# A change to a kernel

A Trainium2 kernel in raw Bass. Each change is traced through the code before it is run; then its result is given, and at the end why.

## The inputs

From the reference program:

~~~python
D_MODEL = 1024
BATCH = 1
SEQ = 512
DEPTH = 2
N_HEADS = 16
N_KV_GROUPS = 2
HEADS_PER_GROUP = N_HEADS // N_KV_GROUPS
HEAD_DIM = 64
N_KV_PARTS = 6
N_BRANCH = 3
L_CMP = 32
STRIDE_CMP = 16
L_SLC = 64
N_SEL = 16
WINDOW = 512
Q_CHUNK = 64
CONV_WIDTH = 31
FFN_HIDDEN = -(-(8 * D_MODEL) // (3 * 256)) * 256
EPS = 1e-6
NEG = -1e30
FORCE = 1e9
CHUNK = 64
N_MEM = 256
A_GROUPS = 4
A_GROUP_DIM = 128
A_WIDTH = A_GROUPS * A_GROUP_DIM
A_BLOCK = 128
FOX_HEADS = 8
FOX_HEAD_DIM = 64
FOX_WIDTH = FOX_HEADS * FOX_HEAD_DIM
Q_BLOCK = 128
POOL_WINDOWS = (2, 4, 8, 16)
POOL_GROUP_DIM = 128
POOL_WIDTH = len(POOL_WINDOWS) * POOL_GROUP_DIM
CONV_WIDTH_2 = 512
CONV_K = 3
MIX_WIDTH = 1024
EVEN_IN = 2 * A_WIDTH + 3 * FOX_WIDTH + FOX_HEADS
ODD_IN = POOL_WIDTH + 3 * CONV_WIDTH_2
XA_HEADS = 4
XA_HEAD_DIM = 128
XA_WIDTH = XA_HEADS * XA_HEAD_DIM
D_FF = -(-(8 * D_MODEL) // (3 * 256)) * 256
N_EVEN = (DEPTH + 1) // 2
N_ODD = DEPTH // 2
_drawn_inputs = setup_inputs
def setup_inputs(seed=0):
    out = dict(first_inputs(seed))
    for name, value in second_inputs(seed + 1).items():
        if name != "x":
            out[name + "_2"] = value
    return out
def setup_inputs(seed=0):
    import zlib
    import numpy as np
    out = dict(_drawn_inputs(seed))
    spreads = {}
    factors = {'a_ln_b': 2.719,
     'cmp_pos_k': 8.0,
     'b_norm': 3.994,
     'g_xa_2': 8.0,
     'g_mem_2': 5.565,
     'xa_gq_2': 8.0,
     'xa_gk_2': 8.0,
     'e_g_qn_2': 6.368,
     'e_g_kn_2': 5.733,
     'o_s_pool_2': 3.029}
    for name, (base, spread) in spreads.items():
        noise = np.random.default_rng([zlib.crc32(name.encode()), seed]).standard_normal(out[name].shape)
        drawn = base * np.exp(spread * noise) if base else spread * noise
        out[name] = __import__('jax').numpy.asarray(drawn.astype(out[name].dtype))
    for name, factor in factors.items():
        out[name] = (out[name] * factor).astype(out[name].dtype)
    return out
~~~

## The kernel

This version passes the check below. Parts that the changes do not touch are left out, as marked.

~~~python
from contextlib import ExitStack
import numpy as np
import concourse.bass as bass
from concourse import mybir
F32 = mybir.dt.float32
FR = mybir.dt.float32r
ALU = mybir.AluOpType
ACT = mybir.ActivationFunctionType
AXX = mybir.AxisListType.X
P = 128
S = 512
NT = S // P
D = 1024
KD = D // P
F = 2816
KF = F // P
# ... lines 17 to 19 left out
XAH = 4
# ... lines 21 to 31 left out
SLOTS = 4
PANEL = 1024
ARENA = 88
RING_BANKS = 4
# ... lines 36 to 50 left out
    def __init__(self, sem):
        self.sem, self.total = sem, 0
# ... lines 53 to 56 left out
def after(eng, signal, value):
    if isinstance(value, int) and value <= 0:
        return
    eng.wait_ge(signal.sem, value)
# ... lines 61 to 68 left out
class Core:
# ... lines 70 to 74 left out
        self.wh = self.place("wh", [P, SLOTS, PANEL], FR)
        self.wl = self.place("wl", [P, SLOTS, PANEL], FR)
        self.xh_at = self.at
        self.xh = self.place("xh", [P, KD, S], FR)
        self.xl_at = self.at
        self.xl = self.place("xl", [P, KD, S], FR)
# ... lines 81 to 99 left out
        self.psum = ctx.enter_context(nc.psum_tensor("psum", [P, 8, S], F32))
        self.landed = [Signal(ctx.enter_context(nc.semaphore(f"landed{i}"))) for i in range(SLOTS)]
        self.weights_high = self.flag("weights_high")
        self.weights_split = self.flag("weights_split")
        self.panels_used = self.flag("panels_used")
        self.banks_freed = self.flag("banks_freed")
# ... lines 106 to 119 left out
    def flag(self, name):
        if name not in self.flags:
            self.flags[name] = Signal(self.ctx.enter_context(self.nc.semaphore(name)))
        return self.flags[name]
    def col(self, name, i=0):
        return self.cols[:, bass.ds(AT[name] + i, 1)]
# ... lines 126 to 132 left out
        slot = n0 % SLOTS
# ... lines 134 to 136 left out
        slot = n0 % SLOTS
# ... lines 138 to 141 left out
    def split_low(self, dve, n0, lap, n):
        slot = n0 % SLOTS
# ... lines 144 to 147 left out
    def ahead(self, split, eng, base, j, i, per):
# ... lines 149 to 155 left out
def three(nc, out, ah, al, bh, bl, start, stop):
    nc.tensor.matmul(out, ah, bh, start=start, stop=False)
    nc.tensor.matmul(out, ah, bl, start=False, stop=False)
    return nc.tensor.matmul(out, al, bh, start=False, stop=stop)
# ... lines 160 to 164 left out
    def scalar(self, act):
        pass
    def vector(self, dve):
        pass
    def tensor(self, pe):
        pass
class Load(Stage):
    def __init__(self, c):
        self.c = c
        self.cols_in = c.flag("cols_in")
        c.x_in = [c.flag(f"x_in{q}") for q in range(KD // 2)]
        self.eps_set = c.flag("eps_set")
        self.gains_merged = c.flag("gains_merged")
# ... lines 178 to 188 left out
    def scalar(self, act):
        act.sem_inc(self.c.weights_high.sem, SLOTS)
        act.wait_ge(self.cols_in.sem, 16)
        act.wait_ge(self.eps_set.sem, 1)
    def vector(self, dve):
        dve.sem_inc(self.c.weights_split.sem, SLOTS)
        dve.sem_inc(self.c.banks_freed.sem, RING_BANKS)
        dve.wait_ge(self.cols_in.sem, 16)
        cols = self.c.cols
        fn, mix, both = (slice(AT[n], AT[n] + KD) for n in ("final_norm", "g_mix", "fn_mix"))
        dve.tensor_tensor(cols[:, both], cols[:, fn], cols[:, mix], ALU.mult).then_inc(self.gains_merged.sem, 1)
    def tensor(self, pe):
        pe.sem_inc(self.c.panels_used.sem, SLOTS)
class FirstPanels(Stage):
    def __init__(self, c):
        self.c = c
    def scalar(self, act):
        for n in range(SLOTS, 2 * SLOTS):
            self.c.split_high(act, n, 1, n)
        act.wait_ge(self.c.consts.sem, 16 * len(SQUARES))
    def vector(self, dve):
        for n in range(SLOTS, 2 * SLOTS):
            self.c.split_low(dve, n, 1, n)
        dve.wait_ge(self.c.consts.sem, 16 * len(SQUARES))
    def tensor(self, pe):
        pe.wait_ge(self.c.consts.sem, 16 * len(SQUARES))
class Prepare(Stage):
    def __init__(self, c, gain, norm=None):
        self.c, self.gain, self.norm = c, gain, norm
        self.high, self.ready = c.flag("x_high"), c.flag("x_ready")
        self.high0, self.ready0 = self.high.reserve(KD), self.ready.reserve(KD)
# ... lines 220 to 265 left out
class Norm(Stage):
    def __init__(self, c, source, now=False):
        self.c, self.source, self.now, self.step = c, source, now, 0
        c.last_norm = self
        self.stat, self.root, self.done = c.flag("stat"), c.flag("root_s"), c.flag("rstd_s")
        self.spread = c.flag("rstd_spread")
        self.stat0, self.root0, self.done0 = self.stat.reserve(1), self.root.reserve(1), self.done.reserve(2)
        self.spread0 = self.spread.reserve(1)
# ... lines 274 to 287 left out
    def along(self, pe):
# ... lines 289 to 295 left out
    def tensor(self, pe):
        if self.now:
            self.sums(pe)
            self.along(pe)
    def scalar(self, act):
        c = self.c
        act.wait_ge(self.stat.sem, self.stat0 + 1)
        after(act, self.done, self.done0)
        c.nc.scalar.activation(c.root_tok[:], c.psum[:, 5, 0:NT], ACT.Sqrt, bias=c.eps[:]).then_inc(self.root.sem, 1)
    def vector(self, dve):
        c = self.c
        dve.wait_ge(self.root.sem, self.root0 + 1)
        dve.reciprocal(c.rstd_tok[:], c.root_tok[:]).then_inc(self.done.sem, 1)
        dve.wait_ge(self.spread.sem, self.spread0 + 1)
        dve.tensor_copy(c.rstd[:], c.psum[:, 4, :]).then_inc(self.done.sem, 1)
        dve.wait_ge(self.done.sem, self.done0 + 2)
class DoubleNorm(Norm):
    BANK = 7
    def __init__(self, c, source):
        self.c, self.source, self.now, self.step = c, source, False, 0
        c.last_norm = self
        self.stat, self.root, self.done = c.flag("stat"), c.flag("root_s"), c.flag("rstd_s")
        self.spread = c.flag("rstd_spread")
# ... lines 319 to 335 left out
    def along(self, pe):
# ... lines 337 to 339 left out
        for bank, r in ((self.BANK, self.one), (4, c.rstd_tok)):
# ... lines 341 to 344 left out
    def scalar(self, act):
        c = self.c
        act.wait_ge(self.stat.sem, self.stat0 + 1)
        after(act, self.done, self.first)
        c.nc.scalar.activation(c.root_tok[:], c.psum[:, 5, 0:NT], ACT.Sqrt, bias=c.eps[:]).then_inc(self.root.sem, 1)
        act.wait_ge(self.done.sem, self.first + 3)
        c.nc.scalar.activation(c.root_tok[:], self.two, ACT.Sqrt, bias=c.eps[:]).then_inc(self.root.sem, 1)
# ... lines 352 to 369 left out
class Gated(Stage):
    def __init__(self, c, weights, pairs, source, norm, hidden=None, conv=None):
        self.c, self.weights, self.pairs, self.source, self.norm = c, weights, pairs, source, norm
        self.hidden, self.conv, self.taps = hidden, conv, None
        self.panel0, self.product0 = c.take_panels(2 * pairs), c.take_products(2 * pairs)
        self.gated = c.flag("gated")
        self.made = c.flag("made")
        self.high = c.flag("hidden_high")
        self.ready = c.flag("hidden_ready")
# ... lines 379 to 388 left out
    def tensor(self, pe):
        c = self.c
        def four(i):
            for j in range(4):
# ... lines 393 to 396 left out
                slot = n0 % SLOTS
# ... lines 398 to 429 left out
    def vector(self, dve):
# ... lines 431 to 434 left out
        def four(i):
            for r in range(2):
# ... lines 437 to 457 left out
                else:
                    dve.tensor_tensor(c.up[:, r, :], c.up[:, r, :], c.pre[:, r, :], ALU.mult).then_inc(
                        self.made.sem, 1)
# ... lines 461 to 465 left out
class Residual(Stage):
    def __init__(self, c, weights, act_parts, source, cuts, pack, gain, bias=None, last=False, weighted=False):
        self.c, self.weights, self.parts, self.source = c, weights, act_parts, source
        self.weighted = weighted
        self.cuts, self.pack, self.gain, self.bias, self.last = cuts, pack, gain, bias, last
        self.norm = c.last_norm
        self.per = KD * len(cuts) // pack
        self.panel0, self.product0 = c.take_panels(self.per), c.take_products(KD)
        self.body = 4 * pack if len(cuts) == 1 else 4
        self.turns = KD // self.body
        self.body_panels = self.body * len(cuts) // pack
        self.within = c.flag("within_panel")
        self.within0 = self.within.reserve(KD - KD // pack)
        self.high, self.ready = c.flag("x_high"), c.flag("x_ready")
# ... lines 480 to 486 left out
    def sync(self, sp):
        c, w = self.c, self.c.dram[self.weights]
        def turn(i):
# ... lines 490 to 500 left out
        repeat(sp, self.turns, turn, straight=self.last)
    def tensor(self, pe):
        c = self.c
        ah, al = self.parts
        def turn(i):
            for m in range(self.body):
# ... lines 507 to 509 left out
                for q, blocks in enumerate(self.cuts):
                    j = (m * len(self.cuts) + q) // self.pack
                    n0 = self.panel0 + j
                    slot = n0 % SLOTS
                    if m % self.pack == 0:
                        pe.wait_ge(c.weights_split.sem, n0 + self.body_panels * i + 1)
                    for b in range(blocks):
                        k = sum(self.cuts[:q]) + b
                        if m == 0:
                            pe.wait_ge(self.source.ready.sem, self.source.ready0 + k + 1)
# ... lines 520 to 522 left out
                    if m % self.pack == self.pack - 1:
                        mm.then_inc(c.panels_used.sem, 1)
                    else:
                        mm.then_inc(self.within.sem, 1)
        repeat(pe, self.turns, turn, straight=self.last)
    def panels_of(self, m):
        if self.pack > 1:
            return [m // self.pack] if m % self.pack == self.pack - 1 else []
        return [m * len(self.cuts) + q for q in range(len(self.cuts))]
    def gpsimd(self, pool):
# ... lines 533 to 537 left out
        if self.weighted:
            pool.wait_ge(self.source.ready.sem, self.source.ready0 + KF)
            pool.memset(c.pre[:, 0, :], 0.0).then_inc(self.w_summed.sem, 1)
        def turn(i):
# ... lines 542 to 555 left out
        repeat(pool, self.turns, turn, straight=self.weighted)
    def scalar(self, act):
        c = self.c
        def turn(i):
            for m in range(self.body):
                if self.gain:
                    at = bass.ds(self.body * i + m, 1)
                    act.wait_ge(c.banks_freed.sem, self.product0 + m + 1 + self.body * i)
                    c.nc.scalar.activation(c.xh[:, at, :], c.x[:, at, :], ACT.Copy,
                                           scale=c.col(self.gain[0], self.gain[1] + m + self.body * i)).then_inc(
                        self.high.sem, 1)
                if self.weighted:
                    after(act, self.w_summed, m + self.body * i)
                    act.activation(c.up[:, m % 2, :].rearrange("p (a n) -> p a n", a=1), c.x[:, at, :], ACT.Square,
                                   scale=c.col("final_norm", m + self.body * i)).then_inc(self.w_squared.sem, 1)
                for j in self.panels_of(m):
                    c.ahead(c.split_high, act, self.panel0, j, i, self.body_panels)
        if self.weighted:
            act.wait_ge(c.flag("gains_merged").sem, 1)
        repeat(act, self.turns, turn, straight=self.last or self.weighted)
    def vector(self, dve):
        c = self.c
        def turn(i):
            for m in range(self.body):
                at = bass.ds(self.body * i + m, 1)
                last = (m // self.pack * len(self.cuts)) + len(self.cuts)
                if m % self.pack == self.pack - 1:
                    dve.wait_ge(c.panels_used.sem, self.panel0 + last + self.body_panels * i)
                else:
                    dve.wait_ge(self.within.sem, self.within0 + m // self.pack + 1)
                bank = (self.product0 + m) % RING_BANKS
                out = c.psum[:, bank:bank + 1, :]
                if self.bias:
                    dve.scalar_tensor_tensor(c.x[:, at, :], out, c.col(self.bias, m + self.body * i), c.x[:, at, :],
# ... lines 590 to 603 stand in the diff
        self.c, self.source = c, source
        self.out_done = c.flag("out_done")
    def gpsimd(self, pool):
        c = self.c
        for m in range(KD):
            pool.wait_ge(c.banks_freed.sem, self.source.product0 + m + 1)
            pool.dma_start(c.dram["out"][m], c.x[:, m, :]).then_inc(self.out_done.sem, 16)
        pool.wait_ge(self.out_done.sem, 16 * KD)
class Chain:
    def __init__(self, eng, signal):
        self.eng, self.flag = eng, signal
    def link(self, ins):
        ins.then_inc(self.flag.sem, 1)
        self.flag.total += 1
        self.eng.wait_ge(self.flag.sem, self.flag.total)
class Convolution(Stage):
# ... lines 620 to 622 left out
    def __init__(self, c, source):
        self.c, self.source = c, source
# ... lines 625 to 645 left out
        self.high, self.ready = c.flag("conv_high_s"), c.flag("conv_ready")
        self.ready0 = 0
# ... lines 648 to 653 left out
    def some(self, dve, count, turn):
        c = self.c
        for _ in range(count):
# ... lines 657 to 664 left out
            if k == 0 and m == pair[0]:
                dve.wait_ge(self.pads.sem, 1)
                dve.wait_ge(self.source.made.sem, self.source.made0 + pair[1] + 1)
            if k == 0:
                dve.tensor_scalar(out, taps, w, c.col("dw_b", m), ALU.mult, ALU.add).then_inc(self.tapped.sem, 1)
# ... lines 670 to 681 left out
    def split_in_high(self, act, m):
        act.wait_ge(self.pads.sem, 1)
        act.wait_ge(self.source.made.sem, self.source.made0 + m + 1)
# ... lines 685 to 689 left out
    def diagonals(self, act, count):
        c = self.c
        for _ in range(count):
# ... lines 693 to 700 left out
            act.activation(self.diag[:, 2 * at, :], c.sq["ident"][:], ACT.Copy,
                           scale=c.col("dw_w", m * TAPS + k)).then_inc(self.diags.sem, 1)
# ... lines 703 to 705 left out
    def vector(self, dve):
# ... lines 707 to 715 left out
        for k, m in enumerate(self.WHOLE):
            dve.wait_ge(self.pe_tapped.sem, 2 * (TAPS - self.OURS) + (k + 1) * TAPS)
            dve.tensor_scalar(self.out[:, m, :], c.psum[:, 6 + k, :], c.col("dw_b", m), None, ALU.add).then_inc(
# ... lines 719 to 738 left out
    def scalar(self, act):
# ... lines 740 to 752 left out
        for m in range(KD + 1):
            if m < KD:
                act.wait_ge(self.ln_scaled.sem, m + 1)
                act.activation(self.out[:, m, :], self.out[:, m, :], ACT.Silu, bias=c.col("ln_b", m)).then_inc(
# ... lines 757 to 789 left out
class PadZeros(Stage):
    def __init__(self, c, buffer, width, signal):
        self.buffer, self.width, self.done = buffer, width, c.flag(signal)
    def gpsimd(self, pool):
        pool.memset(self.buffer[:, :, 0:self.width], 0.0).then_inc(self.done.sem, 1)
class Project(Stage):
    def __init__(self, c, weights, count, parts, source, norm, dest, scale=None, func=None, pad=0, first=0):
        self.c, self.weights, self.count, self.parts, self.source = c, weights, count, parts, source
        self.norm, self.dest, self.scale, self.func, self.pad, self.first = norm, dest, scale, func, pad, first
        self.panel0, self.product0 = c.take_panels(count), c.take_products(count)
        self.acted = c.flag("acted")
        self.acted0 = self.acted.reserve(count) if func else 0
# ... lines 802 to 808 left out
    def tensor(self, pe):
        c = self.c
        ah, al = self.parts
        def four(i):
            for j in range(4):
                n0, t0 = self.panel0 + j, self.product0 + j
                slot = n0 % SLOTS
                after(pe, c.banks_freed, t0 + 4 * i - (RING_BANKS - 1))
                pe.wait_ge(c.weights_split.sem, n0 + 4 * i + 1)
                for k in range(KD):
                    if j == 0:
                        pe.wait_ge(self.source.ready.sem, self.source.ready0 + k + 1)
# ... lines 821 to 823 left out
                mm.then_inc(c.panels_used.sem, 1)
# ... lines 825 to 839 left out
    def vector(self, dve):
        c = self.c
        dve.wait_ge(self.norm.done.sem, self.norm.done0 + 2)
        def four(i):
            for j in range(4):
                dve.wait_ge(c.panels_used.sem, self.panel0 + j + 1 + 4 * i)
                bank = (self.product0 + j) % RING_BANKS
                d = self.dest[:, bass.ds(4 * i + j, 1), self.pad:self.pad + S]
                r = c.rstd[:].rearrange("p (a n) -> p a n", a=1)
                if self.scale:
                    dve.scalar_tensor_tensor(d, c.psum[:, bank:bank + 1, :], c.col(self.scale, j + 4 * i), r, ALU.mult,
# ... lines 851 to 853 left out
                c.ahead(c.split_low, dve, self.panel0, j, i, 4)
        repeat(dve, self.count // 4, four)
class ProjectTokens(Stage):
    def __init__(self, c, weights, parts, source, dest, tiles_=NT, norm=None, func=None):
        self.c, self.weights, self.parts, self.source = c, weights, parts, source
        self.dest, self.tiles, self.norm, self.func = dest, tiles_, norm, func
        self.panel0, self.product0 = c.take_panels(4), c.take_products(4)
        self.acted = c.flag("acted")
        self.acted0 = self.acted.reserve(tiles_) if func else 0
    def sync(self, sp):
        c, w = self.c, self.c.dram[self.weights]
        for j in range(4):
# ... lines 866 to 887 stand in the diff
            c.ahead(c.split_high, act, self.panel0, j, 0, 4)
        for i in range(self.tiles):
            if self.func:
                act.wait_ge(c.banks_freed.sem, self.product0 + i + 1)
# ... lines 892 to 899 stand in the diff
        for i in range(self.tiles):
            bank = (self.product0 + i) % RING_BANKS
            if self.norm:
                dve.tensor_scalar(self.dest[:, i, :], c.psum[:, bank, :], c.rstd_tok[:, i:i + 1], None,
                                  ALU.mult).then_inc(c.banks_freed.sem, 1)
            else:
                dve.tensor_copy(self.dest[:, i, :], c.psum[:, bank, :]).then_inc(c.banks_freed.sem, 1)
        if self.tiles < RING_BANKS:
            dve.wait_ge(c.banks_freed.sem, self.product0 + self.tiles)
            dve.sem_inc(c.banks_freed.sem, RING_BANKS - self.tiles)
class HeadSquares(Stage):
    def __init__(self, sums):
        self.sums = sums
    def scalar(self, act):
        self.sums.square_all(act)
class HeadSums(Stage):
    def __init__(self, c, name, tiles, heads, width, wait, buffers):
        self.buffers = buffers
        self.c, self.tiles, self.heads, self.width, self.held_until = c, tiles, heads, width, wait
        n, self.nt = len(tiles), width // P
# ... lines 920 to 922 left out
        self.root, self.done = c.flag("hn_root"), c.flag("hn_inverse")
# ... lines 924 to 937 left out
    def square_all(self, act):
        self.held_until(act)
        for t, z in enumerate(self.tiles):
            act.activation(self.buffers[t][:, 0:self.width], z, ACT.Square).then_inc(self.squares.sem, 1)
    def scalar(self, act):
        c = self.c
        act.wait_ge(self.stat.sem, self.t0 + len(self.tiles))
        act.activation(self.r[:], c.psum[:, 7, 0:len(self.tiles) * self.nt * self.heads], ACT.Sqrt,
                       bias=c.eps[:]).then_inc(self.root.sem, 1)
    def vector(self, dve):
        dve.wait_ge(self.root.sem, self.r0 + 1)
        dve.reciprocal(self.r[:], self.r[:]).then_inc(self.done.sem, 1)
class HeadScale(Stage):
    def __init__(self, c, sums, gains):
        self.c, self.sums, self.gains = c, sums, gains
        self.spread, self.done = c.flag("hn_spread"), c.flag("hn_done")
        self.wide = c.flag("hn_wide")
        n = len(sums.tiles)
        self.s0, self.d0 = self.spread.reserve(n), self.done.reserve(n)
        self.w0 = self.wide.reserve(n) if sums.heads == 2 else 0
# ... lines 958 to 967 left out
    def tensor(self, pe):
        c, s = self.c, self.sums
        pe.wait_ge(s.done.sem, s.d0 + 1)
        for t in range(len(s.tiles)):
# ... lines 972 to 978 left out
            mm.then_inc(self.spread.sem, 1)
    def vector(self, dve):
        s = self.sums
        for t, z in enumerate(s.tiles):
            dve.wait_ge(self.spread.sem, self.s0 + t + 1)
            dve.scalar_tensor_tensor(z, z, self.gains[t], self.c.psum[:, 5 + t % 2, 0:s.width], ALU.mult,
                                     ALU.mult).then_inc(self.done.sem, 1)
class Split(Stage):
    def __init__(self, c, source, count, parts, first, waits):
        self.c, self.from_, self.count, self.parts, self.first, self.waits = c, source, count, parts, first, waits
        self.turned, self.high = c.flag("o_turned"), c.flag("o_high")
        self.ready = c.flag("o_ready")
        self.t0, self.h0, self.r0 = self.turned.reserve(count), self.high.reserve(count), self.ready.reserve(count)
# ... lines 992 to 1000 left out
    def scalar(self, act):
        c = self.c
        for m in range(self.count):
            act.wait_ge(self.turned.sem, self.t0 + m + 1)
            act.activation(self.parts[0][:, self.first + m, :], c.psum[:, 6 + m % 2, :], ACT.Copy).then_inc(
                self.high.sem, 1)
# ... lines 1007 to 1013 left out
class KeysValues(Stage):
    PARTS = 6
    def __init__(self, c, source, norm):
        self.c, self.source, self.norm = c, source, norm
        self.panel0, self.product0 = c.take_panels(self.PARTS), c.take_products(self.PARTS)
# ... lines 1019 to 1023 left out
        self.high, self.ready = c.flag("xb_high_s"), c.flag("xb_ready")
        self.ready0 = 0
# ... lines 1026 to 1033 left out
    def tensor(self, pe):
        c = self.c
        for j in range(self.PARTS):
            n, t = self.panel0 + j, self.product0 + j
            slot = n % SLOTS
# ... lines 1039 to 1047 left out
    def turn(self, pe):
# ... lines 1049 to 1055 left out
    def keep(self, act, keys):
# ... lines 1057 to 1108 left out
class Compress(Stage):
    HALVES = slice(0, 64), slice(64, 128)
    def __init__(self, c, kv):
# ... lines 1112 to 1174 left out
    def keep(self, dve):
# ... lines 1176 to 1192 left out
class Gates:
    N = 3 * HEADS
    def __init__(self, c, source, comp):
        self.c, self.source, self.comp = c, source, comp
        self.panel0, self.product0 = c.take_panels(1), c.take_products(1)
        c.take_products(3)
        self.gates = c.place("gates", [P, NT, self.N])
        self.done, self.turned, self.kept = c.flag("gates_done"), c.flag("gates_turned"), c.flag("gates_kept")
# ... lines 1201 to 1203 left out
    def product(self, pe):
        c = self.c
        ah, al = self.source.parts
        n, slot = self.panel0, self.panel0 % SLOTS
# ... lines 1208 to 1215 left out
    def turn(self, pe):
# ... lines 1217 to 1237 left out
    def keep(self, dve):
        dve.wait_ge(self.turned.sem, 1)
        dve.tensor_copy(self.gates[:], self.c.psum[:, 5, 0:256].rearrange("p (i n) -> p i n", i=NT)[:, :, 0:self.N]
                        ).then_inc(self.kept.sem, 1)
class CompressedAttention:
    def __init__(self, c, q, kv, comp, gates):
# ... lines 1244 to 1251 left out
        self.chain = c.flag("vector_chain")
# ... lines 1253 to 1275 left out
    def turn(self, pe, quad, bank):
# ... lines 1277 to 1298 left out
    def add(self, dve, g):
        bank = 4 + 2 * g
        dve.wait_ge(self.loaded.sem, 16 * g + 16)
        dve.wait_ge(self.scores.sem, g + 1)
        dve.tensor_tensor(self.t[g][:], self.c.psum[:, bank:bank + 2, :].rearrange("p b (i n) -> p (b i) n", i=2),
                          self.bias[:], ALU.add).then_inc(self.added.sem, 1)
# ... lines 1305 to 1322 left out
class StackedKeys:
    def __init__(self, c, kv, comp):
# ... lines 1325 to 1330 left out
        self.high, self.done = c.flag("k_high"), c.flag("k_stacked")
# ... lines 1332 to 1338 left out
class Queries(Stage):
    def __init__(self, c, kv, comp, gates, keys, norm):
        self.c, self.kv, self.comp, self.gates, self.keys, self.norm = c, kv, comp, gates, keys, norm
        self.panel0, self.product0 = c.take_panels(KD), c.take_products(KD)
# ... lines 1343 to 1345 left out
        self.high, self.done = c.flag("q_high"), c.flag("q_low")
# ... lines 1347 to 1362 left out
        ah, al = self.kv.parts
        n, t = self.panel0 + j, self.product0 + j
        slot = n % SLOTS
# ... lines 1366 to 1441 left out
class BranchAttention(Stage):
# ... lines 1443 to 1446 left out
    def __init__(self, c, queries, keys, kv, comp, gates):
# ... lines 1448 to 1462 left out
        self.ready0 = 0
# ... lines 1464 to 1518 left out
    def turn(self, pe, n):
# ... lines 1520 to 1641 left out
class CausalAttention(Stage):
# ... lines 1643 to 1645 left out
    def __init__(self, c, name, kind, q, tiles_, where, **more):
        self.c, self.kind, self.q, self.tiles, self.more = c, kind, q, tiles_, more
# ... lines 1648 to 1842 left out
class Loads(Stage):
    def __init__(self, c, items, wait, signal):
        self.c, self.items, self.held_until = c, items, wait
        self.done = c.flag(signal)
        self.d0 = self.done.total
        self.done.reserve(16 * len(items))
    def value(self):
        return self.d0 + 16 * len(self.items)
# ... lines 1851 to 1854 left out
class GateNorm(Stage):
    def __init__(self, c, loads, v, v_stage, gain):
        self.c, self.loads, self.v, self.vs, self.gain = c, loads, v, v_stage, gain
        names = ("sg_square", "sg_summed", "sg_root", "sg_ready")
        self.squared, self.summed, self.root, self.normed = [c.flag(n) for n in names]
        self.ms = c.small[:, 0:16]
        self.chain = c.flag("vector_chain")
    def scalar(self, act):
        c = self.c
        for i in range(NT):
            act.wait_ge(self.vs.acted.sem, self.vs.acted0 + i + 1)
            after(act, self.summed, i - 1)
# ... lines 1867 to 1869 left out
    def vector(self, dve):
        c = self.c
        ch = Chain(dve, self.chain)
# ... lines 1873 to 1876 left out
        dve.wait_ge(self.root.sem, 1)
        ch.link(dve.reciprocal(self.ms, self.ms))
        dve.wait_ge(self.loads.done.sem, self.loads.value())
        for i in range(NT):
            for g in range(4):
                v = self.v[:, i, g * P:(g + 1) * P]
# ... lines 1883 to 1893 stand in the diff
        pool.wait_ge(self.loads.done.sem, self.loads.value())
        pool.memset(self.w[64:128, :, 0:64], 0.0).then_inc(self.masked.sem, 1)
    def scalar(self, act):
        c = self.c
        for g in range(4):
            act.wait_ge(self.made.sem, g + 1)
            act.activation(self.parts[0][:, g, :], c.up[:, g % 2, :], ACT.Copy).then_inc(self.high.sem, 1)
    def vector(self, dve):
        c = self.c
        ch = Chain(dve, self.chain)
        dve.wait_ge(self.us.acted.sem, self.us.acted0 + 4)
        for g in range(5):
            if g < 4:
# ... lines 1907 to 1913 stand in the diff
                dve.wait_ge(self.high.sem, g)
                dve.tensor_tensor(self.parts[1][:, g - 1, :], c.up[:, (g - 1) % 2, :],
                                  self.parts[0][:, g - 1, :].bitcast(F32), ALU.subtract).then_inc(self.ready.sem, 1)
    def tensor(self, pe):
        c = self.c
# ... lines 1919 to 1927 stand in the diff
    def __init__(self, c, loads, bf, tri, sums, free):
        self.c, self.loads, self.bf, self.tri, self.sums, self.free = c, loads, bf, tri, sums, free
        self.panel0, self.product0 = c.take_panels(1), c.take_products(1)
        c.take_products(3)
        self.own = c.place("own_sums", [P, NT, FOX])
        self.gq = c.place("fox_gain", [P, 1])
        self.z = [c.small[:, 64 + 32 * k:96 + 32 * k] for k in range(4)]
        self.turned = c.flag("lf_turned")
        names = ("lf_z", "lf_abs", "lf_exp", "lf_ln", "lf_done", "lf_sum", "lf_kept")
        (self.zed, self.absed, self.exped, self.lned, self.lf, self.summed, self.kept) = [c.flag(n) for n in names]
        self.chain = c.flag("vector_chain")
    def sync(self, sp):
        self.c.load_panel(sp, self.panel0, None, self.panel0, self.c.dram["e_w_f"], KD * FOX)
    def tensor(self, pe):
        c = self.c
        slot, n = self.panel0 % SLOTS, self.panel0
        pe.wait_ge(c.weights_split.sem, n + 1)
        after(pe, c.banks_freed, self.product0 - (RING_BANKS - 1))
        for k in range(KD):
            w = slice(k * FOX, (k + 1) * FOX)
# ... lines 1948 to 1961 stand in the diff
        act.activation(self.z[1], self.z[1], ACT.Exp, scale=-1.0).then_inc(self.exped.sem, 1)
        act.wait_ge(self.exped.sem, 1)
# ... lines 1964 to 1991 stand in the diff
        for i in range(NT):
            for j in range(i + 1):
# ... lines 1994 to 1999 stand in the diff
            for i in range(NT):
# ... lines 2001 to 2015 stand in the diff
        self.c, self.loads, self.zc, self.project, self.inv, self.pads = c, loads, zc, project, inv, pads
        self.t = [c.arena(f"pool_t{k}", 74 + 2.5 * k, [P, self.W + S]) for k in range(2)]
        self.pooled = c.flag("pooled")
        self.chain = c.flag("vector_chain")
    def gpsimd(self, pool):
        pool.memset(self.t[0][:, 0:self.W], 0.0).then_inc(self.pads.sem, 1)
        pool.memset(self.t[1][:, 0:self.W], 0.0).then_inc(self.pads.sem, 1)
    def vector(self, dve):
        c, W = self.c, self.W
        ch = Chain(dve, self.chain)
        dve.wait_ge(self.pads.sem, 3)
        dve.wait_ge(self.loads.done.sem, self.loads.value())
        dve.wait_ge(c.banks_freed.sem, self.project.product0 + 4)
        for g, w in enumerate(POOLS):
            src, k = self.zc[:, g, :], 0
            for level in range(g + 1):
                dst = self.t[k]
                shift = 1 << level
                ch.link(dve.tensor_tensor(dst[:, W:], src[:, W:], src[:, W - shift:W + S - shift], ALU.add))
                src, k = dst, 1 - k
            mean = self.t[k]
            ch.link(dve.tensor_scalar(mean[:, W:], src[:, W:], 1.0 / w, None, ALU.mult))
            ch.link(dve.tensor_tensor(mean[:, W:2 * W], src[:, W:2 * W], self.inv[:, g, :], ALU.mult))
# ... lines 2039 to 2041 left out
class ShortTaps(Stage):
    def __init__(self, c, hgg, project, pads):
        self.c, self.hgg, self.project, self.pads = c, hgg, project, pads
        self.xg = c.arena("pool_xg", 65, [P, 4, 2 + S])
        self.chain = c.flag("vector_chain")
    def gpsimd(self, pool):
        pool.memset(self.xg[:, :, 0:2], 0.0).then_inc(self.pads.sem, 1)
    def vector(self, dve):
        c = self.c
        ch = Chain(dve, self.chain)
# ... lines 2052 to 2060 left out
class OddParts(Stage):
    def __init__(self, c, loads, means, hgg, gate, parts, wpool):
        self.c, self.loads, self.means, self.hgg, self.gate = c, loads, means, hgg, gate
        self.parts, self.wpool = parts, wpool
        self.ready, self.high = c.flag("pc_ready"), c.flag("pc_high")
        self.ready0 = 0
        self.mapped, self.made = c.flag("pool_mapped"), c.flag("pc_made")
    def vector(self, dve):
        c = self.c
        dve.wait_ge(c.banks_freed.sem, self.gate.product0 + 4)
        for t in range(4):
            gb = self.hgg[:, 4 + t, :]
            dve.tensor_tensor(gb, self.hgg[:, t, :], gb, ALU.mult).then_inc(self.made.sem, 1)
        dve.wait_ge(self.made.sem, 4)
# ... lines 2075 to 2083 left out
    def scalar(self, act):
# ... lines 2085 to 2089 left out
        for t in range(4):
            act.wait_ge(self.made.sem, t + 1)
            act.activation(self.parts[0][:, 4 + t, :], self.hgg[:, 4 + t, :], ACT.Copy).then_inc(self.high.sem, 1)
    def tensor(self, pe):
        c = self.c
        pe.wait_ge(self.loads.done.sem, self.loads.value())
# ... lines 2096 to 2100 left out
class MemoryLoad(Stage):
    def __init__(self, mem):
        self.mem = mem
    def gpsimd(self, pool):
        self.mem.load(pool)
class Memory(Stage):
    def __init__(self, c, layer, wait, mixer):
# ... lines 2108 to 2120 left out
        self.ready0 = self.s[7]
# ... lines 2122 to 2132 left out
    def tensor(self, pe):
        c = self.c
        pe.wait_ge(self.summed.sem, self.s[2] + KD + 1)
        pe.wait_ge(self.mixer.ready.sem, self.mixer.ready0 + KD)
        pe.matmul(c.psum[:, 6, 0:MEM], c.sq["mean"][:], self.sum[:], start=True, stop=True).then_inc(self.stat.sem, 1)
# ... lines 2138 to 2156 left out
class MemoryKeys(Stage):
    def __init__(self, c, weights, mem, dest):
        self.c, self.weights, self.mem, self.dest = c, weights, mem, dest
        self.panel0, self.product0 = c.take_panels(4), c.take_products(4)
# ... lines 2161 to 2165 left out
    def tensor(self, pe):
        c = self.c
        ah, al = self.mem.parts
# ... lines 2169 to 2178 left out
    def scalar(self, act):
        for j in range(4):
            self.c.ahead(self.c.split_high, act, self.panel0, j, 0, 4)
# ... lines 2182 to 2188 left out
class MemoryAttention(Stage):
    SCALE = 1.0 / float(np.sqrt(P))
    def __init__(self, c, layer, q, keys, values, parts, wait):
# ... lines 2192 to 2203 left out
        self.ready0 = self.b[9]
# ... lines 2205 to 2284 left out
class From:
    def __init__(self, ready, ready0):
        self.ready, self.ready0 = ready, ready0
def plan(c):
    stages = []
    def add(stage):
        stages.append(stage)
        return stage
    def feed_forward(w_in, w_out, source, norm, gain, last=False, weighted=False):
        gated = add(Gated(c, w_in, KF, source, norm, hidden=hidden))
        return add(Residual(c, w_out, hidden, From(gated.ready, gated.ready0), [7, 7, 8], 1, gain, last=last,
                            weighted=weighted))
    def memory_attention(layer, free, w_out, mixer_parts, source):
# ... lines 2298 to 2300 left out
        norm = add(Norm(c, res))
# ... lines 2302 to 2321 left out
        hn = add(HeadScale(c, qsum, [c.col("xa_gq", layer)] * XAH))
        parts = (c.arena(f"xo_high{layer}", 0, [P, XAH, S], FR), c.arena(f"xo_low{layer}", 8, [P, XAH, S], FR))
        def normed(eng):
            eng.wait_ge(hn.done.sem, hn.d0 + XAH)
            eng.wait_ge(c.banks_freed.sem, keys.product0 + XAH + RING_BANKS)
# ... lines 2327 to 2333 left out
    norm = add(Norm(c, start))
# ... lines 2335 to 2340 left out
    norm = add(Norm(c, res))
    res = feed_forward("ffn_in0", "ffn_out0", res, norm, ("kv_norm", 0))
    norm = add(Norm(c, res))
# ... lines 2344 to 2350 left out
    res = add(Residual(c, "w_o", parts, From(att.ready, att.ready0), [KD], 1, ("ffn_norm", KD)))
    norm = add(Norm(c, res))
# ... lines 2353 to 2357 left out
    qk, vv = c.arena("fox_qk", 54, [P, 8, S]), c.arena("fox_v", 70, [P, NT, 512])
# ... lines 2359 to 2363 left out
    loads = add(Loads(c, [(ws[:], c.dram["e_w_s"]), (gv[:], c.dram["e_g_v"].to_broadcast([P, 512])),
# ... lines 2365 to 2367 left out
    up = add(Project(c, "e_w_u", 4, (c.xh, c.xl), start, norm, u, func=ACT.Gelu_apprx_tanh))
    vp = add(ProjectTokens(c, "e_w_v", (c.xh, c.xl), start, v, norm=norm, func=ACT.Gelu_apprx_tanh))
    gate_norm = GateNorm(c, loads, v, vp, gv)
    spatial = SpatialGate(c, loads, u, v, up, gate_norm, ws, bs, parts)
    sums = c.arena("sums", 32, [P, FOX, S])
    def sums_free(act):
        act.wait_ge(spatial.ready.sem, 4)
# ... lines 2375 to 2380 stand in the diff
        eng.wait_ge(spatial.ready.sem, 4)
# ... lines 2382 to 2392 stand in the diff
        pe.wait_ge(hn.done.sem, hn.d0 + 8)
        pe.wait_ge(lf.kept.sem, FOX + 1)
        pe.wait_ge(c.banks_freed.sem, vvp.product0 + 4)
    def fox_other(eng):
        eng.wait_ge(hn.done.sem, hn.d0 + 8)
        eng.wait_ge(lf.kept.sem, FOX + 1)
    att = add(CausalAttention(c, "fox", "fox", qk[:, 0:4, :], 4, (borrowed + 8, borrowed + 16, (78, 80, 82, 84)), keys=qk[:, 4:8, :], values=vv,
                              sums=sums, own_sum=lf.own, mask=mask, out=o, wait_tensor=fox_tensor,
# ... lines 2401 to 2414 left out
    loads = add(Loads(c, [(wpool[:], c.dram["o_w_pool"]), (inv[:], c.dram["inverse_counts"])], arena_free1,
# ... lines 2416 to 2459 left out
def tiles(v):
# ... lines 2461 to 2541 left out
def kernel(**inputs):
# ... lines 2543 to 2546 left out
    dram = {n: nc.dram_tensor(n, a.shape, mybir.dt.from_np(a.dtype), kind="ExternalInput").ap()
            for n, a in arrays.items()}
    dram["out"] = nc.dram_tensor("out", [KD, P, S], F32, kind="ExternalOutput").ap()
# ... lines 2550 to 2552 left out
~~~

## The check

Each version is built for the chip and then run in the instruction-level simulator with its race detector on. The run must end, and the outputs must be finite and agree with the reference within bounds. A version can fail by a data race, a semaphore race, a deadlock, NaN or inf, wrong values, a read of memory that it has not written, or a refusal by the build. The simulator fills memory that was never written with NaN and refuses most reads of bytes that still belong to an earlier tile.

## Change 1, to the kernel above

~~~diff
--- before.py
+++ after.py
@@ -590,14 +590,14 @@
                                              ALU.add, ALU.add).then_inc(c.banks_freed.sem, 1)
                 else:
                     dve.tensor_tensor(c.x[:, at, :], out, c.x[:, at, :], ALU.add).then_inc(c.banks_freed.sem, 1)
-                for j in self.panels_of(m):
-                    c.ahead(c.split_low, dve, self.panel0, j, i, self.body_panels)
                 if self.gain:
                     dve.wait_ge(self.high.sem, self.high0 + m + 1 + self.body * i)
                     dve.scalar_tensor_tensor(c.xl[:, at, :], c.x[:, at, :],
                                              c.col(self.gain[0], self.gain[1] + m + self.body * i),
                                              c.xh[:, at, :].bitcast(F32), ALU.mult, ALU.subtract).then_inc(
                         self.ready.sem, 1)
+                for j in self.panels_of(m):
+                    c.ahead(c.split_low, dve, self.panel0, j, i, self.body_panels)
         repeat(dve, self.turns, turn, straight=self.last)
 class Store(Stage):
     def __init__(self, c, source):
@@ -866,22 +866,24 @@
             n = self.panel0 + j
             c.load_panel(sp, n, None, n, w[j], PANEL)
     def tensor(self, pe):
+        after(pe, self.c.banks_freed, self.product0)
+        for j in range(4):
+            self.panel(pe, j)
+    def panel(self, pe, j):
         c = self.c
         ah, al = self.parts
-        after(pe, c.banks_freed, self.product0)
-        for j in range(4):
-            n = self.panel0 + j
-            slot = n % SLOTS
-            pe.wait_ge(c.weights_split.sem, n + 1)
-            for b in range(2):
-                k = 2 * j + b
-                pe.wait_ge(self.source.ready.sem, self.source.ready0 + k + 1)
-                for i in range(self.tiles):
-                    t = slice(i * P, (i + 1) * P)
-                    w = slice(b * 512, (b + 1) * 512)
-                    mm = three(c.nc, c.psum[:, (self.product0 + i) % RING_BANKS, :], ah[:, k, t], al[:, k, t],
-                               c.wh[:, slot, w], c.wl[:, slot, w], k == 0, k == KD - 1)
-            mm.then_inc(c.panels_used.sem, 1)
+        n = self.panel0 + j
+        slot = n % SLOTS
+        pe.wait_ge(c.weights_split.sem, n + 1)
+        for b in range(2):
+            k = 2 * j + b
+            pe.wait_ge(self.source.ready.sem, self.source.ready0 + k + 1)
+            for i in range(self.tiles):
+                t = slice(i * P, (i + 1) * P)
+                w = slice(b * 512, (b + 1) * 512)
+                mm = three(c.nc, c.psum[:, (self.product0 + i) % RING_BANKS, :], ah[:, k, t], al[:, k, t],
+                           c.wh[:, slot, w], c.wl[:, slot, w], k == 0, k == KD - 1)
+        mm.then_inc(c.panels_used.sem, 1)
     def scalar(self, act):
         c = self.c
         for j in range(4):
@@ -892,8 +894,12 @@
                 act.activation(self.dest[:, i, :], self.dest[:, i, :], self.func).then_inc(self.acted.sem, 1)
     def vector(self, dve):
         c = self.c
-        for j in range(4):
+        for j in range(3):
             c.ahead(c.split_low, dve, self.panel0, j, 0, 4)
+        self.results(dve)
+        c.ahead(c.split_low, dve, self.panel0, 3, 0, 4)
+    def results(self, dve):
+        c = self.c
         dve.wait_ge(c.panels_used.sem, self.panel0 + 4)
         if self.norm:
             dve.wait_ge(self.norm.done.sem, self.norm.done0 + 2)
@@ -1883,11 +1889,13 @@
                 dve.scalar_tensor_tensor(v, v, self.ms[:, 4 * i + g:4 * i + g + 1], self.gain[:, g * P:(g + 1) * P],
                                          ALU.mult, ALU.mult).then_inc(self.normed.sem, 1)
 class SpatialGate(Stage):
+    BANKS = 4, 6, 7, 5
     def __init__(self, c, loads, u, v, u_stage, gate_norm, w, bias, parts):
         self.c, self.loads, self.u, self.v, self.us, self.normed = c, loads, u, v, u_stage, gate_norm.normed
         self.w, self.bias, self.parts = w, bias, parts
         names = ("sg_masked", "sg_mixed", "sg_made", "sg_high", "sg_split")
         self.masked, self.mixed, self.made, self.high, self.ready = [c.flag(n) for n in names]
+        self.zed = c.flag("lf_z")
         self.chain = c.flag("vector_chain")
     def gpsimd(self, pool):
         pool.wait_ge(self.us.norm.stat.sem, self.us.norm.stat0 + 1)
@@ -1907,7 +1915,7 @@
                 dve.wait_ge(self.mixed.sem, g + 1)
                 t = c.pre[:, g % 2, :]
                 ch.link(dve.tensor_tensor(t.rearrange("p (i n) -> p i n", i=NT),
-                                          c.psum[:, 6 + g % 2, :].rearrange("p (i n) -> p i n", i=NT),
+                                          c.psum[:, self.BANKS[g], :].rearrange("p (i n) -> p i n", i=NT),
                                           self.bias[:, g:g + 1, :].to_broadcast([P, NT, P]), ALU.add))
                 dve.tensor_tensor(c.up[:, g % 2, :], t, self.u[:, g, :], ALU.mult).then_inc(self.made.sem, 1)
             if g >= 1:
@@ -1919,9 +1927,10 @@
         pe.wait_ge(self.masked.sem, 1)
         pe.wait_ge(self.normed.sem, 16)
         for g in range(4):
-            after(pe, self.made, g - 1)
+            if self.BANKS[g] == 5:
+                pe.wait_ge(self.zed.sem, NT)
             for i in range(NT):
-                mm = pe.matmul(c.psum[:, 6 + g % 2, i * P:(i + 1) * P], self.v[:, i, g * P:(g + 1) * P],
+                mm = pe.matmul(c.psum[:, self.BANKS[g], i * P:(i + 1) * P], self.v[:, i, g * P:(g + 1) * P],
                                self.w[:, g, :], start=True, stop=True, skip_group_check=True)
             mm.then_inc(self.mixed.sem, 1)
 class LogForget(Stage):
@@ -1948,14 +1957,17 @@
             mm = three(c.nc, c.psum[0:FOX, self.product0 % RING_BANKS, :], c.wh[:, slot, w], c.wl[:, slot, w],
                        c.xh[:, k, :], c.xl[:, k, :], k == 0, k == KD - 1)
         mm.then_inc(c.panels_used.sem, 1)
+    def turn(self, pe):
+        c = self.c
         pe.wait_ge(c.banks_freed.sem, self.product0 + 1)
         for i in range(NT):
             mm = pe.transpose(c.psum[:, 5, i * FOX:(i + 1) * FOX], c.up[0:FOX, 0, i * P:(i + 1) * P],
                               c.sq["ident"][0:FOX, 0:FOX])
         mm.then_inc(self.turned.sem, 1)
     def scalar(self, act):
-        c = self.c
-        c.ahead(c.split_high, act, self.panel0, 0, 0, 1)
+        self.c.ahead(self.c.split_high, act, self.panel0, 0, 0, 1)
+    def logs(self, act):
+        c = self.c
         act.wait_ge(self.zed.sem, NT)
         act.activation(self.z[1], self.z[0], ACT.Abs).then_inc(self.absed.sem, 1)
         act.wait_ge(self.absed.sem, 1)
@@ -1964,28 +1976,39 @@
         act.activation(self.z[1], self.z[1], ACT.Ln, bias=c.sq["ones"][:, 0:1]).then_inc(self.lned.sem, 1)
     def vector(self, dve):
         c = self.c
-        ch = Chain(dve, self.chain)
         bank = self.product0 % RING_BANKS
-        c.ahead(c.split_low, dve, self.panel0, 0, 0, 1)
-        dve.wait_ge(self.loads.done.sem, self.loads.value())
         dve.wait_ge(c.panels_used.sem, self.panel0 + 1)
         dve.tensor_copy(c.up[0:FOX, 0, :], c.psum[0:FOX, bank, :]).then_inc(c.banks_freed.sem, 1)
+        dve.wait_ge(c.banks_freed.sem, self.product0 + 1)
+        dve.sem_inc(c.banks_freed.sem, 3)
+        c.ahead(c.split_low, dve, self.panel0, 0, 0, 1)
+    def forget(self, dve):
+        c = self.c
+        ch = Chain(dve, self.chain)
+        dve.wait_ge(self.loads.done.sem, self.loads.value())
         dve.wait_ge(self.turned.sem, 1)
         for i in range(NT):
             t = slice(i * FOX, (i + 1) * FOX)
             dve.scalar_tensor_tensor(self.z[0][:, t], c.psum[:, 5, t], c.rstd_tok[:, i:i + 1], self.bf[:],
                                      ALU.mult, ALU.add).then_inc(self.zed.sem, 1)
         dve.wait_ge(self.zed.sem, NT)
-        dve.wait_ge(c.banks_freed.sem, self.product0 + 1)
-        dve.sem_inc(c.banks_freed.sem, 3)
         ch.link(dve.tensor_scalar(self.gq[:], c.col("e_gq"), 1.0 / 8, None, ALU.mult))
         ch.link(dve.tensor_scalar(self.z[2], self.z[0], 0.0, None, ALU.min))
         dve.wait_ge(self.lned.sem, 1)
         dve.tensor_tensor(self.z[3], self.z[2], self.z[1], ALU.subtract).then_inc(self.lf.sem, 1)
-class ForgetSums(Stage):
+class ForgetLogs(Stage):
+    def __init__(self, lf):
+        self.lf = lf
+    def tensor(self, pe):
+        self.lf.turn(pe)
+    def scalar(self, act):
+        self.lf.logs(act)
+    def vector(self, dve):
+        self.lf.forget(dve)
+class ForgetSums:
     def __init__(self, c, lf):
         self.c, self.lf = c, lf
-    def tensor(self, pe):
+    def along(self, pe):
         c, s = self.c, self.lf
         lf, tri = s.z[3].rearrange("p (i h) -> p i h", i=NT), s.tri
         pe.wait_ge(s.lf.sem, 1)
@@ -1994,6 +2017,8 @@
                 mm = pe.matmul(c.psum[:, 6, i * FOX:(i + 1) * FOX], tri[:, 0:P] if j == i else tri[:, P:2 * P],
                                lf[:, j, :], start=(j == 0), stop=(j == i), skip_group_check=True)
         mm.then_inc(s.summed.sem, 1)
+    def spread(self, pe):
+        c, s = self.c, self.lf
         pe.wait_ge(s.kept.sem, 1)
         for h in range(FOX):
             after(pe, s.kept, h if h >= 2 else 0)
@@ -2001,15 +2026,51 @@
                 mm = pe.matmul(c.psum[:, 4 + h % 2, i * P:(i + 1) * P], s.own[:, i, h:h + 1].to_broadcast([P, P]),
                                c.sq["ident"][:], start=True, stop=True, skip_group_check=True)
             mm.then_inc(s.summed.sem, 1)
-    def scalar(self, act):
+    def keep(self, act):
         c, s = self.c, self.lf
         act.wait_ge(s.summed.sem, 1)
         act.activation(s.own[:], c.psum[:, 6, 0:NT * FOX].rearrange("p (i h) -> p i h", i=NT), ACT.Copy).then_inc(
             s.kept.sem, 1)
+    def copies(self, act):
+        c, s = self.c, self.lf
         s.free(act)
         for h in range(FOX):
             act.wait_ge(s.summed.sem, h + 2)
             act.activation(s.sums[:, h, :], c.psum[:, 4 + h % 2, :], ACT.Copy).then_inc(s.kept.sem, 1)
+class FoxValues(ProjectTokens):
+    def __init__(self, c, weights, source, dest, norm, head_sums, forget_sums, head_scale):
+        super().__init__(c, weights, (c.xh, c.xl), source, dest, norm=norm)
+        self.head_sums, self.forget_sums, self.head_scale = head_sums, forget_sums, head_scale
+    def tensor(self, pe):
+        after(pe, self.c.banks_freed, self.product0)
+        self.panel(pe, 0)
+        self.panel(pe, 1)
+        self.forget_sums.along(pe)
+        self.head_sums.tensor(pe)
+        self.panel(pe, 2)
+        self.forget_sums.spread(pe)
+        self.panel(pe, 3)
+        self.head_scale.tensor(pe)
+    def scalar(self, act):
+        c = self.c
+        self.head_sums.square_all(act)
+        for j in range(2):
+            c.ahead(c.split_high, act, self.panel0, j, 0, 4)
+        self.forget_sums.keep(act)
+        self.head_sums.scalar(act)
+        c.ahead(c.split_high, act, self.panel0, 2, 0, 4)
+        self.forget_sums.copies(act)
+        c.ahead(c.split_high, act, self.panel0, 3, 0, 4)
+        self.head_scale.scalar(act)
+    def vector(self, dve):
+        c = self.c
+        for j in range(2):
+            c.ahead(c.split_low, dve, self.panel0, j, 0, 4)
+        self.head_sums.vector(dve)
+        c.ahead(c.split_low, dve, self.panel0, 2, 0, 4)
+        self.results(dve)
+        c.ahead(c.split_low, dve, self.panel0, 3, 0, 4)
+        self.head_scale.vector(dve)
 class PoolMeans(Stage):
     W = 16
     def __init__(self, c, loads, zc, project, inv, pads):
@@ -2375,6 +2436,7 @@
     lf = add(LogForget(c, loads, bf, tri, sums, sums_free))
     add(gate_norm)
     qkp = add(Project(c, "e_w_qk", 8, (c.xh, c.xl), start, norm, qk))
+    add(ForgetLogs(lf))
     add(spatial)
     def qk_done(eng):
         eng.wait_ge(c.banks_freed.sem, qkp.product0 + 8)
@@ -2382,11 +2444,8 @@
     rows = [c.pre[:, 0, :], c.pre[:, 1, :], c.up[:, 0, :], c.up[:, 1, :], c.square[:, 0, :], c.square[:, 1, :],
             c.ssq[:], c.rstd[:]]
     qk_sums = HeadSums(c, "fox_rms", [qk[:, t, :] for t in range(8)], 2, S, qk_done, rows)
-    add(HeadSquares(qk_sums))
-    vvp = add(ProjectTokens(c, "e_w_vv", (c.xh, c.xl), start, vv, norm=norm))
-    add(qk_sums)
-    add(ForgetSums(c, lf))
-    hn = add(HeadScale(c, qk_sums, [lf.gq[:] if t < 4 else c.col("e_gk") for t in range(8)]))
+    hn = HeadScale(c, qk_sums, [lf.gq[:] if t < 4 else c.col("e_gk") for t in range(8)])
+    vvp = add(FoxValues(c, "e_w_vv", start, vv, norm, qk_sums, ForgetSums(c, lf), hn))
     o = c.place("fox_o", [P, NT, 512], offset=c.xh_at)
     borrowed = (c.xh_at - c.arena0) / 1024
     def fox_tensor(pe):
~~~

### Trace

1. Hunks in order.
- `Residual.vector`: the `split_low` lookahead moves after the `xl` write; touches `x_high`, `x_ready`, `weights_high`, `weights_split`.
- `ProjectTokens.tensor`: the body becomes `panel(pe, j)`, same instructions.
- `ProjectTokens.vector`: the fourth `split_low` moves after `results`.
- `SpatialGate`: PSUM banks 6,7,6,7 become 4,6,7,5; `after(pe, self.made, g - 1)` is removed; bank 5 waits on `lf_z` >= 4.
- `LogForget`: split into `tensor`/`turn`, `scalar`/`logs`, `vector`/`forget`; `sem_inc(banks_freed, 3)` moves earlier.
- `ForgetLogs`: new stage between `qkp` and `spatial`; touches bank 5, `c.up[0:FOX, 0]`, `z`, `gq`.
- `ForgetSums`: split into `along`, `spread`, `keep`, `copies`; banks 6, 4, 5.
- `FoxValues`: interleaves the value panels with `HeadSums`, `ForgetSums`, `HeadScale`.
- `plan`: `HeadScale` is constructed before `vvp`.

2. `Residual.vector`. For tile m, DVE now waits on `x_high` before its `split_low`. ACT issues the `xh` copy for m after `banks_freed >= product0 + m + 1`, which DVE's add has raised, and before its own `split_high` for m. No cycle forms, because `xh` of m needs `split_high` of earlier m, whose panels PE has finished, and in the weighted stage also `w_summed`, which GpSimd raises behind DVE's adds of earlier m.

3. `ProjectTokens.vector`. `results` waits `panels_used >= panel0 + 4`; PE needs `weights_split >= panel0 + 4`. `Load` presets the count with `SLOTS` and `FirstPanels` splits four more, which suggests a lookahead of four, so the stage's own panels are split by the previous stage; the body of `ahead` is left out. ACT's `split_high` for j=3 needs its panel `landed` and `panels_used`, and neither waits for `results`. The reorder delays the next stage and blocks nothing.

4. `LogForget.vector`. The copy into `c.up[0:FOX, 0, :]` raises `banks_freed` to product0+1, DVE waits for that value, then adds 3. The increment follows a wait on the only outstanding increment, so the count goes p+1 to p+4 in one order. `qkp`'s PE waits `t0 + 4i - 3` = p+1, p+2, p+3, p+4 are met as before, only sooner. The dropped `loads.done` wait guarded `bf`, which `forget` reads after the same wait.

5. `c.up[0:FOX, 0]` now lives until `turn`, after `qkp` on PE. Does anything overwrite it in between? `GateNorm.scalar` squares `v` with `after(act, self.summed, i - 1)`, a two-buffer pattern; its destination is in left-out lines. In the old code ACT reached `GateNorm.scalar` only after `zed >= NT`, so after the transposes; now it reaches it right after `split_high`. If that buffer were `c.up`, this would collide; the deciding lines are left out. `SpatialGate.vector` writes `c.up[:, 0, :]` after `forget`, which waits `turned >= 1`, so that write is ordered.

6. Bank 5 in `turn`. Previous readers: `DoubleNorm.scalar`'s Sqrt on `psum[:, 5, 0:NT]` and after it DVE's multiply on `psum[:, 5, NT:2 * NT]` in `DoubleNorm.vector`, both of which precede the last `rstd_s`; DVE waited on `norm.done` in `up` before raising the `banks_freed` value `turn` waits on. Ordered. `forget` reads bank 5 four times, raising `lf_z` to 4; `SpatialGate` g=3 waits `zed >= NT` before writing bank 5, which closes that overwrite.

7. `SpatialGate` banks. g=0 writes bank 4, last read by `dve.tensor_copy(c.rstd[:], c.psum[:, 4, :])`, followed by `dve.wait_ge(done, done0 + 2)`; PE waits `normed >= 16`, raised later by DVE. g=1 and g=2 write banks 6 and 7, first uses as in the old g=0 and g=1. Each bank is used once, so the removed `made` wait has nothing left to guard inside the stage. DVE reads bank `BANKS[g]` after `mixed >= g + 1` while PE writes other banks.

8. `along` writes bank 6 after `pe.wait_ge(s.lf.sem, 1)` only. The last reader of bank 6 is DVE's g=1 add in `SpatialGate.vector`. `lf` is now raised in `forget`, before that read, so it does not cover it. What else does PE wait on first?
- `after(pe, banks_freed, product0)`: product0 = qkp.product0 + 8, reached by `qkp`'s last evacuation, before `forget`.
- PE's `SpatialGate` waits: `masked`, `normed`, `zed`; all are raised before the read.
- `panel(pe, 0)` and `panel(pe, 1)`: `weights_split >= panel0 + 1`, `+ 2`. With a lookahead of four, these panels are split during `qkp`'s second `four` turn, on DVE before `forget`.
- `source.ready`: raised long before.

9. In the old code, what ordered this write? `ForgetSums.tensor` came after `qk_sums.tensor`, which consumes squares that ACT issues after `qk_done` with `eng.wait_ge(spatial.ready.sem, 4)`. That chain placed every DVE read of banks 6 and 7 before PE's write. In `FoxValues.tensor`, `self.forget_sums.along(pe)` stands before `self.head_sums.tensor(pe)`, so the chain arrives one call too late. The removed `made` wait would also have covered g=0 and g=1 reads only in the old bank mapping. No printed line orders DVE's read of `psum[:, 6, :]` before the matmuls into `psum[:, 6, 0:32]`: a write after read on one bank from two engines. Two panels of 24 matmuls each lie between, so timing may hide it, but no semaphore does. The Trainium skill, page "PSUM — Partial Sum Buffer", states that two engines on one bank and quadrant at once collide and that PSUM must be semaphore-guarded by bank.

10. Could a shorter lookahead close it? If panel0+1 were split in `FoxValues.vector`, `weights_split` would follow `SpatialGate.vector`; but that split waits on `weights_high` from ACT's `ahead`, and `FirstPanels` splitting `SLOTS` panels ahead of any stage points against it. The race stands on the printed lines.

11. Rest of `FoxValues` on PE. `head_sums.tensor` writes bank 7 after the squares, hence after `spatial.ready >= 4`. `spread` writes banks 4 and 5 after that too, plus `kept >= 1`; for h >= 2 it waits `kept >= h`, the copy of h-2. `head_scale.tensor` uses banks 5 and 6 (`5 + t % 2`) after `spread`; the last copy from bank 5 (h=7, `kept` = 9) needs a wait in left-out lines; the old order had the same adjacency, and the deciding lines are not printed.

12. Deadlock check. ACT: squares need `spatial.ready`, independent of `FoxValues`; `split_high` 0, 1 need panels 0, 1; `keep` needs `along`; Sqrt needs `head_sums.tensor`; `split_high` 2 needs panel 2, which precedes `spread`; `copies` feed `spread`; `split_high` 3 needs panel 3. DVE: `results` waits panel 3, which follows `spread`, served by ACT alone. Every wait is met by an earlier item, so the queues advance.

13. `rstd` is among `rows`, overwritten by squares after `qk_done`; `results` uses `rstd_tok`, a different buffer. `gq` is written in `forget`, before `head_scale.vector` on DVE, through `ch.link`.

14. Weighing. The unordered pair on bank 6 (DVE's g=1 read in `SpatialGate`, PE's write in `along`) is present on every schedule as a missing edge, and it comes before anything in `HeadScale`. The possible clash in step 5 rests on unseen lines and would also be a race. The forecast is a data race.

Verdict before the run: it fails with a data race (chance of passing: 22 in 100).

### Result

The version failed with a data race.

~~~text
PsumBankConflict: PSUM bank conflict (core 0): PE WRITE(psum) and the earlier DVE READ(psum) both use PSUM bank 6, partitions 0-31, and nothing orders them: the earlier instruction is DVE instruction #1235 and engine PE is only synchronized with DVE instructions through #1232.
Prior Instruction I-7538 : DVE TensorTensor wait:S[sg_mixed]>=2 out=[dt.float32@pre_58_set+512:[[1024, 128], [1, 512]]] in=[dt.float32@psum_set+3072:[[4096, 128], [1, 512]], dt.float32@b_s_131_set+128:[[512, 128], [0, 4], [1, 128]]] op=AluOpType.add  update:S[vector_chain]++1
Current Instruction I-13887 :  PE Matmult wait:S[lf_done]>=1 out=[dt.float32@psum_set+3072:[[4096, 128], [1, 8]]] in=[dt.float32@small_65_set+160:[[256, 128], [1, 8]], dt.float32@tri_134_set:[[512, 128], [1, 128]]] start_tensor_calc=True stop_tensor_calc=True tile_size=(128, 128) tile_position=(0, 0) 
~~~

## Trying a fix

Step 9 found it: `sg_mixed`>=2 marks DVE's g=1 read of bank 6, `lf_done`>=1 marks PE's `along`. A wait for `sg_made`>=2 follows that chained read. Only `along` needs it: for banks 4, 5 and 7, squares or `kept` carry `spatial.ready` >= 4.

~~~diff
--- before.py
+++ after.py
@@ -2013,4 +2013,5 @@
         lf, tri = s.z[3].rearrange("p (i h) -> p i h", i=NT), s.tri
         pe.wait_ge(s.lf.sem, 1)
+        pe.wait_ge(c.flag("sg_made").sem, 2)
         for i in range(NT):
             for j in range(i + 1):
~~~

DVE links the bank 6 read through `vector_chain` before it issues the multiply that raises `sg_made` to 2, so the read is finished when `along` starts. `SpatialGate` precedes `FoxValues` on every engine and needs nothing from it, so no cycle forms. Increments 3 and 4 follow the counted ones on DVE. What remains is a fault hidden later, chiefly bank 5 between `copies` and `HeadScale`, whose unseen lines likely kept their old adjacency. Chance of passing: 86 in 100.

The patched version passed the check.

The run confirms that waiting for `sg_made` >= 2 orders the bank 6 read before `along`, and that no second fault shows in the simulator; the patched version was not run on a chip. The patch cures the fault and keeps the interleaving. It gives up only the overlap of `along` with DVE's g=0 and g=1 work. That the squares cover bank 7 is a guess at the left-out `HeadSums.tensor`, which the pass supports.

## Why change 1 failed

Two engines that use one PSUM bank and quadrant must be ordered by a semaphore. That is the checker's rule and also that of the Trainium skill, page "PSUM — Partial Sum Buffer". Before the change, the matmuls stood behind `qk_sums` on PE, whose squares likely carried the order. An overlap raises an error and corrupts reads, so a chip is exposed whenever DVE has not finished its g=1 read when PE reaches `along` (not run).

The trace in hindsight. Steps 8 and 9 decided it. One sentence of step 9 is false: the removed `after(pe, self.made, g - 1)` covers the g=0 and g=1 reads whatever the bank mapping. At g=3 it waits `sg_made >= 2`, which follows g=1's add, so in the new mapping it would have ordered this very read of bank 6 before `along`.

Steps 3, 8 and 10 rested on the left-out body of `ahead`; PE's synchronization ending at DVE #1232 bears out that the `weights_split` waits give no later order. Step 9 rested on the left-out `HeadSums.tensor`; the stage order before the change is printed in the diff. The doubts in step 5 (`c.up[0:FOX, 0, :]` against `GateNorm.scalar`) and step 11 (bank 5 in `head_scale.tensor`) concern lines that the patched version leaves untouched, and its run reported no race there.

To carry over. When a PE call is moved ahead of another while stages are interleaved, find the last DVE and ACT accesses, reads and writes alike, to each PSUM bank it writes. Check that a wait issued before the moved call's first write to the bank is met only after them, since the skipped call may have carried the only ordering.
